# Feed-forward gate and up products: hi and lo activations interleaved in one tile, a 512-column matmul, and the low product combined on ScalarE and VectorE

A Trainium2 kernel in raw Bass, reviewed for correctness before it was run.

## The reference

~~~python
import jax, jax.numpy as jnp
from jax import lax
import numpy as np
D_MODEL = 1024
BATCH = 1
SEQ = 256
DEPTH = 2
CHUNK = 64
Q_BLOCK = 128
D_FF = 2816
EPS = 1e-6
MLA_HEADS = 8
MLA_NOPE = 64
MLA_ROPE = 32
MLA_QK = MLA_NOPE + MLA_ROPE
MLA_V = 64
Q_LORA = 256
KV_LORA = 128
ROPE_BASE = 10000.0
RWKV_HEADS = 8
RWKV_HEAD = 64
RWKV_W = RWKV_HEADS * RWKV_HEAD
DECAY_LORA = 64
A_LORA = 64
GATE_LORA = 160
GN_EPS = 64e-5
MLA_W = MLA_HEADS * MLA_V
MIX_W = MLA_W + RWKV_W
MLA_IN = Q_LORA + KV_LORA + MLA_ROPE
RWKV_SIZES = (RWKV_W, DECAY_LORA, RWKV_W, RWKV_W, A_LORA, GATE_LORA)
RWKV_IN = sum(RWKV_SIZES)
N_IN = MLA_IN + RWKV_IN
kernel_name = 'hybrid_mla_rwkv7_macaron_encoder'
f32 = jnp.float32
def _split(x, sizes):
    idx, acc = [], 0
    for s in sizes[:-1]:
        acc += s
        idx.append(acc)
    return jnp.split(x, idx, axis=-1)
def _rms_norm(x, g):
    xf = x.astype(f32)
    y = xf * lax.rsqrt(jnp.mean(xf * xf, axis=-1, keepdims=True) + EPS)
    return (y * g.astype(f32)).astype(x.dtype)
def _swiglu(h, w_gate, w_up, w_down):
    return (jax.nn.silu(h @ w_gate) * (h @ w_up)) @ w_down
def _rope_tables(seq):
    pos = jnp.arange(seq, dtype=f32)
    inv_freq = ROPE_BASE ** (-jnp.arange(0, MLA_ROPE, 2, dtype=f32) / MLA_ROPE)
    ang = pos[:, None] * inv_freq[None, :]
    return jnp.cos(ang)[None, :, None, :], jnp.sin(ang)[None, :, None, :]
def _rope_tail(x, cos, sin):
    nope, pe = x[..., :MLA_NOPE], x[..., MLA_NOPE:].astype(f32)
    half = MLA_ROPE // 2
    x1, x2 = pe[..., :half], pe[..., half:]
    rot = jnp.concatenate([x1 * cos - x2 * sin, x2 * cos + x1 * sin], axis=-1).astype(x.dtype)
    return jnp.concatenate([nope, rot], axis=-1)
def _chunk_causal_attention(q, k, v):
    B, S, H, Dq = q.shape
    Dv = v.shape[-1]
    nb = S // Q_BLOCK
    scale = MLA_QK ** -0.5
    qt = q.transpose(0, 2, 1, 3).reshape(B, H, nb, Q_BLOCK, Dq).transpose(2, 0, 1, 3, 4)
    kt = k.transpose(0, 2, 1, 3)
    vt = v.transpose(0, 2, 1, 3)
    key_chunk = jnp.arange(S) // CHUNK
    def block(args):
        qb, i = args
        s = jnp.einsum('bhqd,bhkd->bhqk', qb, kt).astype(f32) * scale
        q_chunk = (i * Q_BLOCK + jnp.arange(Q_BLOCK)) // CHUNK
        mask = key_chunk[None, :] <= q_chunk[:, None]
        s = jnp.where(mask[None, None], s, -jnp.inf)
        pr = jax.nn.softmax(s, axis=-1).astype(vt.dtype)
        return jnp.einsum('bhqk,bhkd->bhqd', pr, vt)
    o = lax.map(block, (qt, jnp.arange(nb)))
    return o.transpose(1, 0, 3, 2, 4).reshape(B, S, H * Dv)
def _mla(p, q_lat_norm, w_q_up, kv_lat_norm, w_kv_up, q_norm, k_norm, cos, sin):
    B, S, _ = p.shape
    q_lat, kv_lat, k_pe = _split(p, [Q_LORA, KV_LORA, MLA_ROPE])
    q = (_rms_norm(q_lat, q_lat_norm) @ w_q_up).reshape(B, S, MLA_HEADS, MLA_QK)
    kv = (_rms_norm(kv_lat, kv_lat_norm) @ w_kv_up).reshape(B, S, MLA_HEADS, MLA_NOPE + MLA_V)
    k_nope, v = kv[..., :MLA_NOPE], kv[..., MLA_NOPE:]
    k = jnp.concatenate([k_nope, jnp.broadcast_to(k_pe[:, :, None, :], (B, S, MLA_HEADS, MLA_ROPE))], axis=-1)
    q = _rope_tail(_rms_norm(q, q_norm), cos, sin)
    k = _rope_tail(_rms_norm(k, k_norm), cos, sin)
    return _chunk_causal_attention(q, k, v)
def _rwkv7(p, mu, w0, w2, a0, a2, g2, k_k, k_a, r_k, gn_gain, gn_bias):
    B, S, _ = p.shape
    prev = jnp.pad(p[:, :-1], ((0, 0), (1, 0), (0, 0)))
    p = p + mu * (prev - p)
    r, w_l, k, v, a_l, g_l = _split(p, list(RWKV_SIZES))
    w = -jax.nn.softplus(-(w0 + jnp.tanh(w_l) @ w2).astype(f32)) - 0.5
    decay = jnp.exp(-jnp.exp(w))
    a = jax.nn.sigmoid((a0 + a_l @ a2).astype(f32))
    g = jax.nn.sigmoid(g_l) @ g2
    def heads(t):
        return t.astype(f32).reshape(B, S, RWKV_HEADS, RWKV_HEAD)
    r, k, v, a, decay = heads(r), heads(k), heads(v), heads(a), heads(decay)
    kk = k * k_k.astype(f32).reshape(RWKV_HEADS, RWKV_HEAD)
    kk = kk / jnp.maximum(jnp.sqrt(jnp.sum(kk * kk, axis=-1, keepdims=True)), 1e-12)
    k = k * (1.0 + (a - 1.0) * k_a.astype(f32).reshape(RWKV_HEADS, RWKV_HEAD))
    xs = tuple(jnp.moveaxis(t, 1, 0) for t in (r, decay, k, v, -kk, kk * a))
    def step(state, inp):
        r_t, w_t, k_t, v_t, a_t, b_t = inp
        sa = jnp.einsum('bhvk,bhk->bhv', state, a_t)
        state = state * w_t[:, :, None, :] + sa[..., None] * b_t[:, :, None, :] + v_t[..., None] * k_t[:, :, None, :]
        return state, jnp.einsum('bhvk,bhk->bhv', state, r_t)
    state0 = jnp.zeros((B, RWKV_HEADS, RWKV_HEAD, RWKV_HEAD), f32)
    _, y = lax.scan(step, state0, xs)
    y = jnp.moveaxis(y, 0, 1)
    mean = jnp.mean(y, axis=-1, keepdims=True)
    var = jnp.mean((y - mean) ** 2, axis=-1, keepdims=True)
    y = ((y - mean) * lax.rsqrt(var + GN_EPS)).reshape(B, S, RWKV_W)
    y = y * gn_gain.astype(f32) + gn_bias.astype(f32)
    bonus = jnp.sum(r * k * r_k.astype(f32), axis=-1, keepdims=True) * v
    y = (y + bonus.reshape(B, S, RWKV_W)) * g.astype(f32)
    return y.astype(p.dtype)
def setup_inputs(seed: int = 0) -> dict:
    key = jax.random.key(seed)
    ks = jax.random.split(key, 40)
    cnt = [0]
    L = DEPTH
    def nxt():
        kk = ks[cnt[0]]
        cnt[0] += 1
        return kk
    def nrm(shape, scale):
        return jax.random.normal(nxt(), shape, jnp.float32) * scale
    def gain(shape):
        return 1.0 + nrm(shape, 0.05)
    def unif(shape, lo, hi):
        return jax.random.uniform(nxt(), shape, jnp.float32, lo, hi)
    return {
        'x': nrm((BATCH, SEQ, D_MODEL), 1.0),
        'ffn1_norm': gain((L, D_MODEL)),
        'ffn1_w_gate': nrm((L, D_MODEL, D_FF), D_MODEL ** -0.5),
        'ffn1_w_up': nrm((L, D_MODEL, D_FF), D_MODEL ** -0.5),
        'ffn1_w_down': nrm((L, D_FF, D_MODEL), D_FF ** -0.5),
        'mix_norm': gain((L, D_MODEL)),
        'w_in': nrm((L, D_MODEL, N_IN), D_MODEL ** -0.5),
        'q_lat_norm': gain((L, Q_LORA)),
        'w_q_up': nrm((L, Q_LORA, MLA_HEADS * MLA_QK), Q_LORA ** -0.5),
        'kv_lat_norm': gain((L, KV_LORA)),
        'w_kv_up': nrm((L, KV_LORA, MLA_HEADS * (MLA_NOPE + MLA_V)), KV_LORA ** -0.5),
        'q_norm': gain((L, MLA_QK)),
        'k_norm': gain((L, MLA_QK)),
        'shift_mu': unif((L, RWKV_IN), 0.0, 1.0),
        'w0': unif((L, RWKV_W), -4.0, 0.0),
        'w2': nrm((L, DECAY_LORA, RWKV_W), 0.5 * DECAY_LORA ** -0.5),
        'a0': nrm((L, RWKV_W), 0.1),
        'a2': nrm((L, A_LORA, RWKV_W), A_LORA ** -0.5),
        'g2': nrm((L, GATE_LORA, RWKV_W), GATE_LORA ** -0.5),
        'k_k': 0.85 + nrm((L, RWKV_W), 0.05),
        'k_a': gain((L, RWKV_W)),
        'r_k': nrm((L, RWKV_HEADS, RWKV_HEAD), 0.1),
        'gn_gain': gain((L, RWKV_W)),
        'gn_bias': nrm((L, RWKV_W), 0.02),
        'out_norm_mla': gain((L, MLA_W)),
        'out_norm_rwkv': gain((L, RWKV_W)),
        'w_out': nrm((L, MIX_W, D_MODEL), MIX_W ** -0.5),
        'ffn2_norm': gain((L, D_MODEL)),
        'ffn2_w_gate': nrm((L, D_MODEL, D_FF), D_MODEL ** -0.5),
        'ffn2_w_up': nrm((L, D_MODEL, D_FF), D_MODEL ** -0.5),
        'ffn2_w_down': nrm((L, D_FF, D_MODEL), D_FF ** -0.5),
    }
def reference(x, ffn1_norm, ffn1_w_gate, ffn1_w_up, ffn1_w_down, mix_norm, w_in,
              q_lat_norm, w_q_up, kv_lat_norm, w_kv_up, q_norm, k_norm,
              shift_mu, w0, w2, a0, a2, g2, k_k, k_a, r_k, gn_gain, gn_bias,
              out_norm_mla, out_norm_rwkv, w_out,
              ffn2_norm, ffn2_w_gate, ffn2_w_up, ffn2_w_down):
    S = x.shape[1]
    cos, sin = _rope_tables(S)
    for l in range(DEPTH):
        x = x + 0.5 * _swiglu(_rms_norm(x, ffn1_norm[l]), ffn1_w_gate[l], ffn1_w_up[l], ffn1_w_down[l])
        p = _rms_norm(x, mix_norm[l]) @ w_in[l]
        y_mla = _mla(p[..., :MLA_IN], q_lat_norm[l], w_q_up[l], kv_lat_norm[l], w_kv_up[l],
                     q_norm[l], k_norm[l], cos, sin)
        y_rwkv = _rwkv7(p[..., MLA_IN:], shift_mu[l], w0[l], w2[l], a0[l], a2[l], g2[l],
                        k_k[l], k_a[l], r_k[l], gn_gain[l], gn_bias[l])
        y = jnp.concatenate([_rms_norm(y_mla, out_norm_mla[l]), _rms_norm(y_rwkv, out_norm_rwkv[l])], axis=-1)
        x = x + y @ w_out[l]
        x = x + 0.5 * _swiglu(_rms_norm(x, ffn2_norm[l]), ffn2_w_gate[l], ffn2_w_up[l], ffn2_w_down[l])
    return x
_drawn_inputs = setup_inputs
def setup_inputs(seed=0):
    import zlib
    import numpy as np
    out = dict(_drawn_inputs(seed))
    spreads = {}
    factors = {'k_k': 2.86, 'gn_bias': 3.239, 'ffn2_norm': 2.701}
    for name, (base, spread) in spreads.items():
        noise = np.random.default_rng([zlib.crc32(name.encode()), seed]).standard_normal(out[name].shape)
        drawn = base * np.exp(spread * noise) if base else spread * noise
        out[name] = __import__('jax').numpy.asarray(drawn.astype(out[name].dtype))
    for name, factor in factors.items():
        out[name] = (out[name] * factor).astype(out[name].dtype)
    return out
~~~

## The kernel before

This version passed the check below.

Parts that the change does not touch are left out, as marked.

~~~python
from contextlib import ExitStack
import numpy as np
import concourse.bass as bass
from concourse import mybir
F32 = mybir.dt.float32
F32R = mybir.dt.float32r
BF16 = mybir.dt.bfloat16
I32 = mybir.dt.int32
ALU = mybir.AluOpType
ACT = mybir.ActivationFunctionType
AX_X = mybir.AxisListType.X
P = 128
SEQ, D, DEPTH, F = 256, 1024, 2, 2816
DT, FT = D // P, F // P
H, NOPE, ROPE, DV = 8, 64, 32, 64
QK = NOPE + ROPE
QL, KVL = 256, 128
RW, HEAD, C = 512, 64, 64
NC = SEQ // C
HP = RW // P
G = NC * HP
MLA_IN = QL + KVL + ROPE
O_R = MLA_IN
O_WL = O_R + RW
O_K = O_WL + 64
O_V = O_K + RW
O_AL = O_V + RW
O_GL = O_AL + 64
GLORA = 160
EPS, GN_EPS = 1e-6, 64e-5
DECAY = float(np.exp(-0.5))
SCALE = float(QK) ** -0.5
LEVELS = 5
NEG = -1e30
ROWS = [("ffn1_norm", "ffn1_norm", 0, 8), ("mix_norm", "mix_norm", 0, 8), ("ffn2_norm", "ffn2_norm", 0, 8),
# ... lines 36 to 42 left out
ROW = {}
# ... lines 44 to 47 left out
NROWS = _n
MU_N = ROW["mu_wa"] + 1 - ROW["mu_r"]
CONST = {}
# ... lines 51 to 55 left out
NCONST = _n
# ... lines 57 to 92 left out
RW_TILES = ["wa"] + [f"r{i}" for i in range(4)] + [f"k{i}" for i in range(4)] + [f"v{i}" for i in range(4)] + ["g0", "g1"]
LAT_TILES = ["q0", "q1", "kv"]
MIX_BLOCKS = RW_TILES + LAT_TILES + ["pe", "kvup", "qup0", "qup1"] + [f"out{i}" for i in range(8)]
FFN_BLOCKS = 3 * FT
LAYER_BLOCKS = 2 * FFN_BLOCKS + len(MIX_BLOCKS)
RING = 3
# ... lines 99 to 120 left out
def block_width(name):
    return 768 if name[:3] == "qup" else 1024
def ffn_order(eng, gate, up, down):
    gate(0, 0), up(0, 0), gate(1, 1), up(1, 1), down(0, 0)
    with eng.Fori(0, FT // 2 - 1) as i:
# ... lines 126 to 129 left out
LO, UP = slice(0, 64), slice(64, 128)
def newton(prefix):
    return [f"{prefix}_{s}" for s in ("shift", "seed") + tuple(f"{x}{i}" for i in range(3) for x in ("sq", "err", "y"))]
NORM_V = [f"lo{i}" for i in range(4)] + ["ms"] + newton("norm") + ["rcol", "row"]
NORM_A = [f"hi{i}" for i in range(4)] + ["sq"]
LV = range(1, LEVELS + 1)
# ... lines 136 to 141 left out
QK_STEPS = [["qkms"] + newton("qk"), ["qkn"], ["qkg"], ["rope_m0", "rope0"], ["rope_m1", "rope1"]]
Y_STEPS = [["yms"] + newton("ym"), ["ye0", "yg0"], ["yg1"], ["ylo0"]]
MIX_V = (["prm1", "prm", "omm", "half_wa", "one_k"] + NORM_V + shift_steps() + ["gs", "kkms"] + newton("kk") + ["kkw", "lat_copy", "a", "kk"]
# ... lines 145 to 157 left out
MIX_A = (NORM_A + [f"mu_{t}" for t in RW_TILES[:5]] + ["tanh_w"] + [f"mu_{t}" for t in RW_TILES[5:9]]
# ... lines 159 to 163 left out
MIX_P = (["prm1", "prm", "rb", "z", "a", "kkss", "kkb", "latss", "gup", "peT", "latb", "bsum"]
# ... lines 165 to 171 left out
         + ["mean", "var", "gvb", "rms", "sum0", "sum1", "sum2"])
def mu_col(tile):
    return {"wa": ("mu_wa", 0), "g0": ("mu_g", 0), "g1": ("mu_g2", 0)}.get(tile) or (f"mu_{tile[0]}", int(tile[1]))
def build(nc, x, par, w, consts, out):
    with ExitStack() as ctx:
        def sb(name, shape, dt=F32):
            return ctx.enter_context(nc.sbuf_tensor(name, shape, dt))
        def sem(name):
            return ctx.enter_context(nc.semaphore(name))
        bank = [ctx.enter_context(nc.psum_tensor(f"bank{i}", [P, 512], F32)) for i in range(8)]
        cst = sb("cst", [P, NCONST])
        rows1 = sb("rows1", [8, P])
        rows = sb("rows", [NROWS - 8, P])
        prm = sb("prm", [P, NROWS])
        omm = sb("omm", [P, MU_N])
        half = sb("half", [P, 12])
        qkgain = sb("qkgain", [P, 2, QK])
        xtok = sb("xtok", [P, 2, D])
        xhi = sb("xhi", [P, DT, SEQ], F32R)
        xlo = sb("xlo", [P, DT, SEQ], F32R)
        raw = sb("raw", [P, RING, 1024])
        whi = sb("whi", [P, RING, 1024], F32R)
        wlo = sb("wlo", [P, RING, 1024], F32R)
        hhi = sb("hhi", [P, 2, SEQ], F32R)
        hlo = sb("hlo", [P, 2, SEQ], F32R)
        root = sb("root", [P, 3, 32])
        R = sb("R", [P, SEQ])
        rcol = sb("rcol", [P, 2])
        scaled = sb("scaled", [P, 2, SEQ])
        ymr = sb("ymr", [P, 2])
        zeros = sb("zeros", [P, 512], BF16)
        E = sb("E", [P, G, C + 1])
        stat = sb("stat", [P, 256])
        shift = sb("shift", [P, 2, SEQ + 1])
        lora = sb("lora", [P, 3, SEQ])
        kpe = sb("kpe", [P, 2, ROPE])
        work = sb("work", [P, 16, 1024])
        gram = sb("gram", [P, 2, 2, G, C])
        tokens = sb("tokens", [P, 3, G, C])
        solved = sb("solved", [P, G, C])
        qk_sq = sb("qk_sq", [P, 3072])
        def unit(i, n=1):
            return work[:, i:i + n, :].rearrange("p u n -> p (u n)")
        def stacks(i):
# ... lines 216 to 221 left out
        AR = double(12)
        bC, kC = stacks(14), stacks(15)
        M1, M2 = (gram[:, i].rearrange("p s g i -> p g s i") for i in range(2))
        b_tok, k_tok, v_tok = (tokens[:, i] for i in range(3))
        tC, pC, uC = stacks(0), stacks(7), stacks(1)
        rec = unit(3).rearrange("p (s h i) -> p s h i", s=4, h=HP)
        yT, yN, ysc, scrap = unit(4), unit(5), unit(8), unit(8)
        lat = unit(3)[:, 0:768].rearrange("p (t n) -> p t n", t=3)
        lat_sq = unit(5)[:, 0:768].rearrange("p (t n) -> p t n", t=3)
        qk = unit(3, 3).rearrange("p (t s h d) -> p t s h d", t=2, s=2, h=H)
        rope = [lora[:, 0, :], lora[:, 1, :], lora[:, 2, :], scaled[:, 0, :]]
        qkT = [unit(u, 2).rearrange("p (h n) -> p h n", h=H) for u in (7, 0)]
        V = unit(6).rearrange("p (t h d) -> p t h d", t=2, h=H)
        prob = unit(3, 3)[:, 0:1536].rearrange("p (h k) -> p h k", h=4)
        probT = unit(3, 3)[:, 1536:3072].rearrange("p (m n) -> p m n", m=3)
        ymla = unit(9).rearrange("p (t n) -> p t n", t=2)
        ymT = unit(6).rearrange("p (f n) -> p f n", f=4)
        xsq = unit(3, 2).rearrange("p (t n) -> p t n", t=2)
        ft = unit(5).rearrange("p (s n) -> p s n", n=SEQ)
        gs = unit(6)[:, 0:512].rearrange("p (s n) -> p s n", n=SEQ)
        def con(name):
            lo, hi = CONST[name]
            return cst[:, lo:hi]
        ident = con("ident")
        def col(name, i=0):
            return prm[:, ROW[name] + i:ROW[name] + i + 1]
        const_in, rows1_in, rows_in, small_in, half_in = (sem(s) for s in ("const_in", "rows1_in",
                                                                                 "rows_in", "small_in",
                                                                                 "half_in"))
        x_in = [sem(f"x_in{i}") for i in range(2)]
        raw_in = [sem(f"raw_in{i}") for i in range(RING)]
        hi_ready = sem("hi_ready")
        lo_ready = sem("lo_ready")
        w_used = sem("w_used")
        x_ready = sem("x_ready")
        tanh_done, hhi_done, hlo_done = sem("tanh_done"), sem("hhi_done"), sem("hlo_done")
        h_steps = sem("h_steps")
        once = sem("once")
        x_turned, out_done = sem("x_turned"), sem("out_done")
        ffn_dve, ffn_act, ffn_pe = Steps(sem("ffn_dve"), NORM_V), Steps(sem("ffn_act"),
                                                                        NORM_A), Steps(sem("ffn_pe"),
                                                                                       ["rb", "sum0", "sum1", "sum2"])
        mix_dve, mix_act, mix_pe = Steps(sem("mix_dve"), MIX_V), Steps(sem("mix_act"),
                                                                       MIX_A), Steps(sem("mix_pe"), MIX_P)
        mix_pool = Steps(sem("mix_pool"), ["kk2", "r_c", "rrk", "rk"])
        ONCE = 4
        def quarter(phase, i):
            return (phase - 1) * 4 + (i + 1)
        def turned(phase, i):
            return phase * 4 + (i + 1)
        def mixed(l, name):
            return mix_block(l, name).number + (RING + 1)
        def x_quarter(i):
            return xtok[:, i % 2, 512 * (i // 2):512 * (i // 2 + 1)]
        def turn_bank(phase, t):
            b = ((5, 6, 7, 0), (4, 5, 6, 7), (0, 1, 2, 3))[phase % 3][t // 2]
            return bank[b][:, SEQ * (t % 2):SEQ * (t % 2 + 1)]
        def tile_done(l, which, kind, f):
            return ffn_block(l, which, kind, f).number + (RING + 1)
        block = ctx.enter_context(nc.Block())
# ... lines 282 to 306 left out
        def _(sp):
# ... lines 308 to 311 left out
            def load(b, dst, src):
                sp.wait_ge(lo_ready, b.number + 1)
                sp.dma_start(dst, src).then_inc(raw_in[b.slot], 16)
            def columns(src, l, first, n=P):
                return src[bass.ds(l, 1), :, bass.ds(first, n)].rearrange("a (t p) n -> p (a t) n", p=P)
            def in_slot(b, n=P):
# ... lines 318 to 332 left out
            def ffn_loads(l, which):
                wg, wu, wd = (w[f"ffn{which + 1}_w_{s}"] for s in ("gate", "up", "down"))
                def gate(f, parity):
                    b = ffn_block(l, which, "gate", f)
                    load(b, in_slot(b), columns(wg, l, f * P))
                    if isinstance(f, int) and f == 1 and which == 0:
                        parameter_rows(l)
                def up(f, parity):
                    b = ffn_block(l, which, "up", f)
                    load(b, in_slot(b), columns(wu, l, f * P))
                def down(f, parity):
                    b = ffn_block(l, which, "down", f)
                    load(b, raw[:, b.slot, :],
                         wd[bass.ds(l, 1), bass.ds(f * P, P), :].rearrange("a p n -> p (a n)"))
                ffn_order(sp, gate, up, down)
            def flat(name, l, lo=None, hi=None):
                v = w[name][bass.ds(l, 1)] if lo is None else w[name][bass.ds(l, 1), lo:hi]
                return v.rearrange("a p n -> p (a n)")
# ... lines 351 to 394 left out
        ROWS_IN, SMALL_IN = 16 * len(ROWS), 16 * 6
        @block.scalar
        def _(act):
            def split(b, width=1024, halves=None):
                act.wait_ge(raw_in[b.slot], b.fills * 16)
                if halves is not None:
                    act.wait_ge(half_in, halves * 16)
                act.wait_ge(w_used, b.number + 1)
                nc.scalar.activation(whi[:, b.slot, 0:width], raw[:, b.slot, 0:width],
                                     ACT.Copy).then_inc(hi_ready, 1)
            def norm(st, phase, gain, between):
                for i in range(4):
# ... lines 407 to 415 left out
                                               accum_out=stat[:, 192 + tt:193 + tt])
                ins.then_inc(st.sem, st.step("sq"))
            def ffn(l, which):
                rnd = l * 2 + which
                split(ffn_block(l, which, "gate", 0))
                split(ffn_block(l, which, "up", 0))
                if which == 0:
                    act.wait_ge(mix_dve.sem, mix_dve.at(l, "prm1"))
                norm(ffn_act, l * 3 + 2 * which, f"ffn{which + 1}_norm",
                     lambda: split(ffn_block(l, which, "gate", 1)))
                def gate(f, parity):
                    if not (isinstance(f, int) and f < 2):
                        split(ffn_block(l, which, "gate", f))
                def up(f, parity):
                    if not (isinstance(f, int) and f == 0):
                        split(ffn_block(l, which, "up", f))
                def down(f, parity):
                    tile = rnd * FT + f
                    act.wait_ge(h_steps, tile * 4 + 9)
                    nc.scalar.activation(ft[:, parity, :], gs[:, parity, :], ACT.Tanh,
                                         scale=0.5).then_inc(tanh_done, 1)
                    split(ffn_block(l, which, "down", f))
                    act.wait_ge(h_steps, tile * 4 + 12)
                    act.wait_ge(w_used, ffn_block(l, which, "up", 0).number + (f * 3 + 1))
                    nc.scalar.activation(hhi[:, parity, :], ft[:, 2 + parity, :], ACT.Copy).then_inc(hhi_done, 1)
                ffn_order(act, gate, up, down)
            def mixing(l):
                def ahead(i):
                    if i < len(MIX_BLOCKS):
                        split(mix_block(l, MIX_BLOCKS[i]), block_width(MIX_BLOCKS[i]),
                              {0: l * 2 + 1, Q0: l * 2 + 2}.get(i))
                Q0 = MIX_BLOCKS.index("q0")
                ahead(0), ahead(1)
                norm(mix_act, l * 3 + 1, "mix_norm", lambda: ahead(2))
                ahead(3)
                for i, t in enumerate(RW_TILES):
                    if i:
                        ahead(i + 3)
                    act.wait_ge(mix_dve.sem, mix_dve.at(l, f"pr_{t}"))
                    nc.scalar.activation(shift[:, i % 2, 1:SEQ + 1], scaled[:, i % 2, :], ACT.Copy,
                                         scale=col(*mu_col(t))).then_inc(mix_act.sem, mix_act.step(f"mu_{t}"))
# ... lines 457 to 485 left out
                ahead(len(RW_TILES) + 4), ahead(len(RW_TILES) + 5), ahead(len(RW_TILES) + 6)
                act.wait_ge(w_used, mixed(l, "pe"))
                act.wait_ge(mix_dve.sem, mix_dve.at(l, "sh_g1"))
                nc.scalar.activation(scaled[96:128, 1, :], bank[2][96:128, 0:SEQ],
                                     ACT.Copy).then_inc(mix_act.sem, mix_act.step("pe_T"))
                act.wait_ge(mix_pe.sem, mix_pe.at(l, "gup"))
                for j in range(2):
# ... lines 493 to 499 left out
                act.wait_ge(mix_dve.sem, mix_dve.at(l, "lat_n"))
                nc.scalar.activation(xhi[:, 0:3, :], lat, ACT.Copy).then_inc(mix_act.sem, mix_act.step("lat_hi"))
                for j in range(4):
                    act.wait_ge(mix_dve.sem, mix_dve.at(l, f"kn{j}"))
                    t, hf = j // 2, j % 2
                    nc.scalar.activation(V[:, t, 4 * hf:4 * hf + 4, :],
                                         bank[j][:].rearrange("p (h d) -> p h d", h=4)[:, :, NOPE:],
                                         ACT.Copy).then_inc(mix_act.sem, mix_act.step(f"v{j}"))
                act.wait_ge(mix_dve.sem, mix_dve.at(l, "qe3"))
                nc.scalar.activation(qk_sq[:], unit(3, 3), ACT.Square).then_inc(mix_act.sem, mix_act.step("qksq"))
                ahead(len(RW_TILES) + 7), ahead(len(RW_TILES) + 8), ahead(len(RW_TILES) + 9)
                for k in LV:
                    for b in range(2):
                        act.wait_ge(mix_pe.sem, mix_pe.at(l, f"p{k}_{b}"))
                        dst = solved[:, 8 * b:8 * b + 8, :] if k == LEVELS else pC[:, 8 * b:8 * b + 8, :]
                        nc.scalar.activation(dst, bank[2 + b][:].rearrange("p (g i) -> p g i", g=8),
                                             ACT.Copy).then_inc(mix_act.sem, mix_act.step(f"pc{k}_{b}"))
                    if k in (1, 2):
                        name, dst = (("tk", k_tok), ("tv", v_tok))[k - 1]
# ... lines 519 to 541 left out
                act.wait_ge(mix_dve.sem, mix_dve.at(l, "yg1"))
                nc.scalar.activation(xhi[:, 0:4, :], ymT, ACT.Copy).then_inc(mix_act.sem, mix_act.step("yhi0"))
                out0 = MIX_BLOCKS.index("out0")
                assert out0 == len(RW_TILES) + 7
                act.wait_ge(mix_dve.sem, mix_dve.at(l, "yc"))
                nc.scalar.activation(ysc, yT, ACT.Square).then_inc(mix_act.sem, mix_act.step("gsq"))
                ahead(out0 + 3), ahead(out0 + 4)
                act.wait_ge(mix_dve.sem, mix_dve.at(l, "gm"))
                for j in range(HP):
                    nc.scalar.activation(xhi[:, 4 + j, :], yN[:, SEQ * j:SEQ * (j + 1)], ACT.Copy,
                                         scale=col("out_norm_rwkv", j)).then_inc(mix_act.sem, mix_act.step(f"yhi{4 + j}"))
                nc.scalar.activation(ysc, yN, ACT.Square).then_inc(mix_act.sem, mix_act.step("rsq"))
                for i in range(out0 + 5, len(MIX_BLOCKS)):
                    ahead(i)
            act.wait_ge(once, ONCE)
            for l in range(DEPTH):
                ffn(l, 0)
                mixing(l)
                ffn(l, 1)
        @block.vector
        def _(dve):
            V_ = nc.vector
            dve.sem_inc(lo_ready, RING)
            dve.sem_inc(h_steps, 8)
            def split(b, width=1024):
                dve.wait_ge(hi_ready, b.number + 1)
                V_.tensor_tensor(wlo[:, b.slot, 0:width], raw[:, b.slot, 0:width],
                                 whi[:, b.slot, 0:width].bitcast(F32), ALU.subtract).then_inc(lo_ready, 1)
            def rsqrt(st, rnd, prefix, n, dst=None):
                v, y, t = (root[:, i, 0:n] for i in range(3))
                def did(name, ins):
                    ins.then_inc(st.sem, st.step(f"{prefix}_{name}"))
                    dve.wait_ge(st.sem, st.at(rnd, f"{prefix}_{name}"))
                did("shift", V_.tensor_scalar(t.bitcast(I32), v.bitcast(I32), 1, None, ALU.logical_shift_right))
                did("seed",
                    V_.tensor_scalar(y.bitcast(I32), t.bitcast(I32), -1.0, float(0x5F3759DF), ALU.mult,
                                     ALU.add))
                for i in range(3):
                    did(f"sq{i}", V_.tensor_tensor(t, y, y, ALU.mult))
                    did(f"err{i}", V_.scalar_tensor_tensor(t, t, -0.5, v, ALU.mult, ALU.mult))
                    did(f"y{i}", V_.scalar_tensor_tensor(dst if dst is not None and i == 2 else y, t, 1.5, y,
                                                         ALU.add, ALU.mult))
            def norm(st, sta, stp, rnd, phase, gain, b0, between, before_row, residual=None):
                if residual is not None:
                    for i in range(4):
                        residual(i)
                for i in range(4):
                    dve.wait_ge(sta.sem, sta.at(rnd, f"hi{i}"))
                    for t in (2 * i, 2 * i + 1):
                        ins = V_.scalar_tensor_tensor(xlo[:, t, :], turn_bank(phase, t), col(gain, t),
                                                      xhi[:, t, :].bitcast(F32), ALU.mult, ALU.subtract)
                    ins.then_inc(st.sem, st.step(f"lo{i}"))
                between()
                dve.wait_ge(sta.sem, sta.at(rnd, "sq"))
                V_.tensor_scalar(root[:, 0, 0:2], stat[:, 192:194], 1.0 / D, EPS, ALU.mult,
                                 ALU.add).then_inc(st.sem, st.step("ms"))
                dve.wait_ge(st.sem, st.at(rnd, "ms"))
                rsqrt(st, rnd, "norm", 2)
                before_row()
                V_.tensor_copy(rcol[:], root[:, 1, 0:2]).then_inc(st.sem, st.step("rcol"))
                dve.wait_ge(stp.sem, stp.at(rnd, "rb"))
                V_.tensor_copy(R[:], bank[b0][:, 0:SEQ]).then_inc(st.sem, st.step("row"))
                dve.wait_ge(st.sem, st.at(rnd, "row"))
            def parameters(l):
                dve.wait_ge(mix_pe.sem, mix_pe.at(l, "prm"))
                V_.tensor_copy(prm[:, 8:NROWS], bank[2][:, 0:NROWS - 8]).then_inc(mix_dve.sem, mix_dve.step("prm"))
                dve.wait_ge(mix_dve.sem, mix_dve.at(l, "prm"))
                m = ROW["mu_r"]
                V_.tensor_scalar(omm[:], prm[:, m:m + MU_N], -1.0, 1.0, ALU.mult, ALU.add).then_inc(mix_dve.sem, mix_dve.step("omm"))
                V_.tensor_scalar(half[:, 0:8], prm[:, ROW["w0"]:ROW["w0"] + 8], 0.5, None,
                                 ALU.mult).then_inc(mix_dve.sem, mix_dve.step("half_wa"))
                V_.tensor_scalar(half[:, 8:12], prm[:, ROW["k_a"]:ROW["k_a"] + 4], -1.0, 1.0, ALU.mult,
                                 ALU.add).then_inc(mix_dve.sem, mix_dve.step("one_k"))
            def ffn_residual(l, which):
                def quarter_of(i):
                    if i < 3:
                        dve.wait_ge(ffn_pe.sem, ffn_pe.at(l * 2 + which, f"sum{i}"))
                    else:
                        dve.wait_ge(w_used, tile_done(l, which, "down", FT - 1))
                    V_.scalar_tensor_tensor(x_quarter(i), bank[i][:], 0.25, x_quarter(i), ALU.mult,
                                            ALU.add).then_inc(x_ready, 1)
                return quarter_of
            def mix_residual(l):
                def quarter_of(i):
                    if i < 3:
                        dve.wait_ge(mix_pe.sem, mix_pe.at(l, f"sum{i}"))
                    else:
                        dve.wait_ge(w_used, mixed(l, "out7"))
                    V_.scalar_tensor_tensor(x_quarter(i), bank[4 + i][:], root[:, 1, i % 2:i % 2 + 1], x_quarter(i),
                                            ALU.mult, ALU.add).then_inc(x_ready, 1)
                return quarter_of
            def ffn(l, which):
                rnd = l * 2 + which
                split(ffn_block(l, which, "gate", 0))
                def between():
                    split(ffn_block(l, which, "up", 0))
                    split(ffn_block(l, which, "gate", 1))
                norm(ffn_dve, ffn_act, ffn_pe, rnd, l * 3 + 2 * which, f"ffn{which + 1}_norm", 0,
                     between, lambda: split(ffn_block(l, which, "up", 1)),
                     mix_residual(l) if which else ffn_residual(l - 1, 1) if l else None)
                if which == 0:
                    parameters(l)
                def gate(f, parity):
                    if not (isinstance(f, int) and f < 2):
                        split(ffn_block(l, which, "gate", f))
                def up(f, parity):
                    if not (isinstance(f, int) and f < 2):
                        split(ffn_block(l, which, "up", f))
                def down(f, parity):
                    tile = rnd * FT + f
                    g, u, t, h = bank[4 + parity], bank[6 + parity], ft[:, parity, :], ft[:, 2 + parity, :]
                    dve.wait_ge(w_used, tile_done(l, which, "gate", f))
                    V_.tensor_tensor(gs[:, parity, :], g[:, 0:SEQ], R[:], ALU.mult).then_inc(h_steps, 1)
                    dve.wait_ge(w_used, tile_done(l, which, "up", f))
                    V_.tensor_tensor(h, u[:, 0:SEQ], R[:], ALU.mult).then_inc(h_steps, 1)
                    dve.wait_ge(h_steps, tile * 4 + 10)
                    V_.tensor_tensor(h, h, gs[:, parity, :], ALU.mult).then_inc(h_steps, 1)
                    dve.wait_ge(tanh_done, tile + 1)
                    dve.wait_ge(h_steps, tile * 4 + 11)
                    V_.scalar_tensor_tensor(h, t, 1.0, h, ALU.add, ALU.mult).then_inc(h_steps, 1)
                    split(ffn_block(l, which, "down", f))
                    dve.wait_ge(hhi_done, tile + 1)
                    V_.tensor_tensor(hlo[:, parity, :], h, hhi[:, parity, :].bitcast(F32),
                                     ALU.subtract).then_inc(hlo_done, 1)
                ffn_order(dve, gate, up, down)
                if which == 0:
                    split(mix_block(l, MIX_BLOCKS[0]))
            def mixing(l):
                def ahead(i):
                    if i < len(MIX_BLOCKS):
                        split(mix_block(l, MIX_BLOCKS[i]), block_width(MIX_BLOCKS[i]))
                def tiles(v, j):
                    return v[:, SEQ * j:SEQ * (j + 1)]
                def chunked(v):
                    return v.rearrange("p (h c i) -> p c h i", h=HP, c=NC)
                def grouped(v):
                    return v.rearrange("p (c h) i -> p c h i", h=HP)
# ... lines 679 to 686 left out
                def scale(i):
                    if i >= 2:
                        dve.wait_ge(mix_dve.sem, mix_dve.at(l, f"sh_{RW_TILES[i - 2]}"))
                    dve.wait_ge(w_used, mixed(l, RW_TILES[i]))
                    V_.tensor_tensor(scaled[:, i % 2, :], bank[i % 4][:, 0:SEQ], R[:],
                                     ALU.mult).then_inc(mix_dve.sem, mix_dve.step(f"pr_{RW_TILES[i]}"))
                scale(0)
                for i, t in enumerate(RW_TILES):
# ... lines 695 to 701 left out
                    V_.scalar_tensor_tensor(dest[t], scaled[:, i % 2, :], omm[:, m:m + 1],
                                            shift[:, i % 2, 0:SEQ], ALU.mult, ALU.add).then_inc(mix_dve.sem, mix_dve.step(f"sh_{t}"))
                    if t == "k3":
                        dve.wait_ge(mix_dve.sem, mix_dve.at(l, "sh_k3"))
# ... lines 706 to 708 left out
                    if t == "v0":
                        dve.wait_ge(mix_act.sem, mix_act.at(l, "tz"))
                        V_.tensor_scalar(zl, zl, -DECAY / 2, -DECAY / 2, ALU.mult,
                                         ALU.add).then_inc(mix_dve.sem, mix_dve.step("lw"))
                    if t == "v2":
                        dve.wait_ge(mix_dve.sem, mix_dve.at(l, "lw"))
# ... lines 715 to 719 left out
                V_.tensor_scalar(lora[:, 1:3, :], lora[:, 1:3, :], 0.5, 0.5, ALU.mult,
                                 ALU.add).then_inc(mix_dve.sem, mix_dve.step("gs"))
                ahead(len(RW_TILES) + 3)
                dve.wait_ge(mix_pe.sem, mix_pe.at(l, "kkss"))
                V_.tensor_scalar(root[:, 0, 0:16], bank[4][:, 0:16], 1e-24, None, ALU.max).then_inc(mix_dve.sem, mix_dve.step("kkms"))
                dve.wait_ge(mix_dve.sem, mix_dve.at(l, "kkms"))
                rsqrt(mix_dve, l, "kk", 16)
                V_.tensor_copy(sc.rearrange("p (g i) -> p g i", g=16),
                               root[:, 1, 0:16].unsqueeze(2).to_broadcast((P, 16, 64))).then_inc(mix_dve.sem, mix_dve.step("kkw"))
                dve.wait_ge(mix_dve.sem, mix_dve.at(l, "lc"))
                dve.wait_ge(w_used, mixed(l, "kv"))
                for j in range(3):
                    ins = V_.tensor_tensor(lat[:, j, :], bank[(len(RW_TILES) + j) % 4][:, 0:SEQ], R[:],
                                           ALU.mult)
                ins.then_inc(mix_dve.sem, mix_dve.step("lat_copy"))
                dve.wait_ge(mix_act.sem, mix_act.at(l, "ta"))
                V_.tensor_scalar(ta, ta, 0.5, 0.5, ALU.mult, ALU.add).then_inc(mix_dve.sem, mix_dve.step("a"))
                dve.wait_ge(mix_pe.sem, mix_pe.at(l, "kkb"))
                for b in range(2):
# ... lines 739 to 990 left out
                dve.wait_ge(mix_dve.sem, mix_dve.at(l, "gg"))
                V_.tensor_tensor(yN, yN, bonus, ALU.add).then_inc(mix_dve.sem, mix_dve.step("gb"))
                dve.wait_ge(mix_dve.sem, mix_dve.at(l, "gb"))
                V_.tensor_tensor(yN, yN, gT, ALU.mult).then_inc(mix_dve.sem, mix_dve.step("gm"))
                ahead(out0 + 4)
                for j in range(HP):
                    dve.wait_ge(mix_act.sem, mix_act.at(l, f"yhi{4 + j}"))
                    V_.scalar_tensor_tensor(xlo[:, 4 + j, :], tiles(yN, j), col("out_norm_rwkv", j),
                                            xhi[:, 4 + j, :].bitcast(F32), ALU.mult,
                                            ALU.subtract).then_inc(mix_dve.sem, mix_dve.step(f"ylo{4 + j}"))
                dve.wait_ge(w_used, mixed(l, "out3"))
                for i in range(4):
                    V_.scalar_tensor_tensor(x_quarter(i), bank[i][:], ymr[:, i % 2:i % 2 + 1], x_quarter(i), ALU.mult,
                                            ALU.add).then_inc(mix_dve.sem, mix_dve.step(f"resm{i}"))
                ahead(out0 + 5)
                dve.wait_ge(mix_pe.sem, mix_pe.at(l, "rms"))
                V_.tensor_scalar(root[:, 0, 0:2], bank[0][:, 0:2], 1.0 / RW, EPS, ALU.mult,
                                 ALU.add).then_inc(mix_dve.sem, mix_dve.step("rms"))
                dve.wait_ge(mix_dve.sem, mix_dve.at(l, "rms"))
                rsqrt(mix_dve, l, "rms", 2)
# ... lines 1011 to 1023 left out
        def _(pe):
# ... lines 1025 to 1049 left out
            def spread_heads(b0):
# ... lines 1051 to 1053 left out
                return ins
            def norm_rows(st, stv, rnd, b0):
                pe.wait_ge(stv.sem, stv.at(rnd, "norm_y2"))
                for n in range(2):
                    ins = spread_rows(bank[b0][:, P * n:P * (n + 1)], n)
                ins.then_inc(st.sem, st.step("rb"))
            def keep_clock(b, n):
                for _ in range(n):
                    mm(bank[b][:], zeros[:, 0:P], zeros[:], start=True, stop=True)
            def split_ready(b):
                pe.wait_ge(lo_ready, b.number + (RING + 1))
            def column_tile(b, out, wait=None):
                for t in range(DT):
                    if wait is not None and t % 2 == 0:
                        wait(t // 2)
                    s = slice(P * t, P * (t + 1))
                    ins = three(out, whi[:, b.slot, s], wlo[:, b.slot, s], xhi[:, t, :], xlo[:, t, :], t == 0,
                                t == DT - 1)
                return ins
            def ffn(l, which):
                rnd = l * 2 + which
                turn_x(l * 3 + 2 * which)
                def gate(f, parity):
                    first = isinstance(f, int) and f == 0
                    b = ffn_block(l, which, "gate", f)
                    split_ready(b)
                    pe.wait_ge(h_steps, (rnd * FT + f) * 4 + 2)
                    def low_ready(i):
                        pe.wait_ge(ffn_dve.sem, ffn_dve.at(rnd, f"lo{i}"))
                    column_tile(b, bank[4 + parity][:, 0:SEQ], low_ready if first else None).then_inc(w_used, 1)
                    if isinstance(f, int) and f == 1:
                        norm_rows(ffn_pe, ffn_dve, rnd, 0)
                        if which == 0:
                            pe.wait_ge(rows_in, l * ROWS_IN + ROWS_IN)
                            turn(bank[2][:, 0:NROWS - 8], rows[:]).then_inc(mix_pe.sem, mix_pe.step("prm"))
                def up(f, parity):
                    b = ffn_block(l, which, "up", f)
                    split_ready(b)
                    column_tile(b, bank[6 + parity][:, 0:SEQ]).then_inc(w_used, 1)
                def down(f, parity):
                    first, last = isinstance(f, int) and f == 0, isinstance(f, int) and f == FT - 1
                    b = ffn_block(l, which, "down", f)
                    split_ready(b)
                    if first:
                        pe.wait_ge(ffn_dve.sem, ffn_dve.at(rnd, "row"))
                        if which == 0:
                            pe.wait_ge(mix_dve.sem, mix_dve.at(l, "prm"))
                    pe.wait_ge(hlo_done, (rnd * FT + f) + 1)
                    if last and which and l + 1 < DEPTH:
                        first_gains(l + 1)
                    for q in range(4):
                        n, s = slice(P * (q % 2), P * (q % 2 + 1)), slice(512 * (q // 2), 512 * (q // 2 + 1))
                        ins = three(bank[q][:], hhi[:, parity, n], hlo[:, parity, n], whi[:, b.slot, s],
                                    wlo[:, b.slot, s], first, last, skip_group_check=True)
                        if last and q < 3:
                            ins.then_inc(ffn_pe.sem, ffn_pe.step(f"sum{q}"))
                    ins.then_inc(w_used, 1)
                ffn_order(pe, gate, up, down)
            def mixing(l):
# ... lines 1113 to 1119 left out
                for i, t in enumerate(tiles):
# ... lines 1121 to 1124 left out
                    for kt in range(DT):
# ... lines 1126 to 1128 left out
                        ins = three(out, whi[:, b.slot, s], wlo[:, b.slot, s], xhi[:, kt, :], xlo[:, kt, :],
                                    kt == 0, kt == DT - 1)
                    ins.then_inc(w_used, 1)
                    if t == "r1":
                        norm_rows(mix_pe, mix_dve, l, 7)
# ... lines 1134 to 1152 left out
                ins = column_tile(b, bank[2][:, 0:SEQ])
                ins.then_inc(w_used, 1)
                pe.wait_ge(mix_act.sem, mix_act.at(l, "lat_sq"))
                one = con("ones")[:, 0:1]
# ... lines 1157 to 1161 left out
                ins.then_inc(mix_pe.sem, mix_pe.step("latss"))
                pe.wait_ge(mix_dve.sem, mix_dve.at(l, "gs"))
                for j in range(4):
                    o = bank[4 + j // 2][:, SEQ * (j % 2):SEQ * (j % 2 + 1)]
# ... lines 1166 to 1396 left out
_VECTORS = ['ffn1_norm', 'mix_norm', 'q_lat_norm', 'kv_lat_norm', 'q_norm', 'k_norm', 'shift_mu', 'w0', 'a0',
            'k_k', 'k_a', 'r_k', 'gn_gain', 'gn_bias', 'out_norm_mla', 'out_norm_rwkv', 'ffn2_norm']
_WEIGHTS = ['ffn1_w_gate', 'ffn1_w_up', 'ffn1_w_down', 'w_in', 'w_q_up', 'w_kv_up', 'w2', 'a2', 'g2', 'w_out',
            'ffn2_w_gate', 'ffn2_w_up', 'ffn2_w_down']
def kernel(**inputs):
# ... lines 1402 to 1405 left out
    for name in ['x'] + _VECTORS + _WEIGHTS:
        a = np.ascontiguousarray(inputs[name])
        arrays[f"in_{name}_dram"] = a
        aps[name] = nc.dram_tensor(f"in_{name}_dram", a.shape, mybir.dt.from_np(a.dtype),
                                   kind="ExternalInput").ap()
    arrays["in_consts_dram"] = shape_constants()
    consts = nc.dram_tensor("in_consts_dram", (P, NCONST), F32, kind="ExternalInput").ap()
    out = nc.dram_tensor("out_0_dram", (1, SEQ, D), F32, kind="ExternalOutput").ap()
# ... lines 1414 to 1417 left out
~~~

## The change

The gate and up projections split each fp32 product into three F32R matmuls that share the stationary operands `whi` and `wlo`. The change stores `xhi` and `xlo` side by side in `x2`, so that one 512-column matmul with `whi` produces hi·hi in the lower half of a PSUM bank and hi·lo in the upper half. A second matmul with `wlo` adds lo·hi to the lower half. ScalarE copies the upper half to `lows`, and VectorE adds the two halves before the existing multiply by `R`, which saves one matmul per K tile.

~~~diff
--- before.py
+++ after.py
@@ -186,10 +186,10 @@
         omm = sb("omm", [P, MU_N])
         half = sb("half", [P, 12])
         qkgain = sb("qkgain", [P, 2, QK])
         xtok = sb("xtok", [P, 2, D])
-        xhi = sb("xhi", [P, DT, SEQ], F32R)
-        xlo = sb("xlo", [P, DT, SEQ], F32R)
+        x2 = sb("x2", [P, DT, 2, SEQ], F32R)
+        xhi, xlo = x2[:, :, 0, :], x2[:, :, 1, :]
         raw = sb("raw", [P, RING, 1024])
         whi = sb("whi", [P, RING, 1024], F32R)
         wlo = sb("wlo", [P, RING, 1024], F32R)
         hhi = sb("hhi", [P, 2, SEQ], F32R)
@@ -237,8 +237,9 @@
         ymla = unit(9).rearrange("p (t n) -> p t n", t=2)
         ymT = unit(6).rearrange("p (f n) -> p f n", f=4)
         xsq = unit(3, 2).rearrange("p (t n) -> p t n", t=2)
         ft = unit(5).rearrange("p (s n) -> p s n", n=SEQ)
+        lows = unit(2).rearrange("p (s k n) -> p s k n", s=2, k=2)
         gs = unit(6)[:, 0:512].rearrange("p (s n) -> p s n", n=SEQ)
         def con(name):
             lo, hi = CONST[name]
             return cst[:, lo:hi]
@@ -255,8 +256,9 @@
         w_used = sem("w_used")
         x_ready = sem("x_ready")
         tanh_done, hhi_done, hlo_done = sem("tanh_done"), sem("hhi_done"), sem("hlo_done")
         h_steps = sem("h_steps")
+        low_copied = sem("low_copied")
         once = sem("once")
         x_turned, out_done = sem("x_turned"), sem("out_done")
         ffn_dve, ffn_act, ffn_pe = Steps(sem("ffn_dve"), NORM_V), Steps(sem("ffn_act"),
                                                                         NORM_A), Steps(sem("ffn_pe"),
@@ -430,13 +432,18 @@
                     if not (isinstance(f, int) and f == 0):
                         split(ffn_block(l, which, "up", f))
                 def down(f, parity):
                     tile = rnd * FT + f
-                    act.wait_ge(h_steps, tile * 4 + 9)
+                    act.wait_ge(h_steps, tile * 6 + 3)
+                    for i, kind in enumerate(("gate", "up")):
+                        act.wait_ge(w_used, tile_done(l, which, kind, f))
+                        nc.scalar.activation(lows[:, parity, i, :], bank[4 + 2 * i + parity][:, SEQ:2 * SEQ],
+                                             ACT.Copy).then_inc(low_copied, 1)
+                    act.wait_ge(h_steps, tile * 6 + 14)
                     nc.scalar.activation(ft[:, parity, :], gs[:, parity, :], ACT.Tanh,
                                          scale=0.5).then_inc(tanh_done, 1)
                     split(ffn_block(l, which, "down", f))
-                    act.wait_ge(h_steps, tile * 4 + 12)
+                    act.wait_ge(h_steps, tile * 6 + 18)
                     act.wait_ge(w_used, ffn_block(l, which, "up", 0).number + (f * 3 + 1))
                     nc.scalar.activation(hhi[:, parity, :], ft[:, 2 + parity, :], ACT.Copy).then_inc(hhi_done, 1)
                 ffn_order(act, gate, up, down)
             def mixing(l):
@@ -561,9 +568,9 @@
         @block.vector
         def _(dve):
             V_ = nc.vector
             dve.sem_inc(lo_ready, RING)
-            dve.sem_inc(h_steps, 8)
+            dve.sem_inc(h_steps, 12)
             def split(b, width=1024):
                 dve.wait_ge(hi_ready, b.number + 1)
                 V_.tensor_tensor(wlo[:, b.slot, 0:width], raw[:, b.slot, 0:width],
                                  whi[:, b.slot, 0:width].bitcast(F32), ALU.subtract).then_inc(lo_ready, 1)
@@ -649,16 +656,20 @@
                         split(ffn_block(l, which, "up", f))
                 def down(f, parity):
                     tile = rnd * FT + f
                     g, u, t, h = bank[4 + parity], bank[6 + parity], ft[:, parity, :], ft[:, 2 + parity, :]
-                    dve.wait_ge(w_used, tile_done(l, which, "gate", f))
-                    V_.tensor_tensor(gs[:, parity, :], g[:, 0:SEQ], R[:], ALU.mult).then_inc(h_steps, 1)
-                    dve.wait_ge(w_used, tile_done(l, which, "up", f))
-                    V_.tensor_tensor(h, u[:, 0:SEQ], R[:], ALU.mult).then_inc(h_steps, 1)
-                    dve.wait_ge(h_steps, tile * 4 + 10)
+                    dve.wait_ge(low_copied, tile * 2 + 1)
+                    V_.tensor_tensor(gs[:, parity, :], g[:, 0:SEQ], lows[:, parity, 0, :], ALU.add).then_inc(h_steps, 1)
+                    dve.wait_ge(h_steps, tile * 6 + 13)
+                    V_.tensor_tensor(gs[:, parity, :], gs[:, parity, :], R[:], ALU.mult).then_inc(h_steps, 1)
+                    dve.wait_ge(low_copied, tile * 2 + 2)
+                    V_.tensor_tensor(h, u[:, 0:SEQ], lows[:, parity, 1, :], ALU.add).then_inc(h_steps, 1)
+                    dve.wait_ge(h_steps, tile * 6 + 15)
+                    V_.tensor_tensor(h, h, R[:], ALU.mult).then_inc(h_steps, 1)
+                    dve.wait_ge(h_steps, tile * 6 + 16)
                     V_.tensor_tensor(h, h, gs[:, parity, :], ALU.mult).then_inc(h_steps, 1)
                     dve.wait_ge(tanh_done, tile + 1)
-                    dve.wait_ge(h_steps, tile * 4 + 11)
+                    dve.wait_ge(h_steps, tile * 6 + 17)
                     V_.scalar_tensor_tensor(h, t, 1.0, h, ALU.add, ALU.mult).then_inc(h_steps, 1)
                     split(ffn_block(l, which, "down", f))
                     dve.wait_ge(hhi_done, tile + 1)
                     V_.tensor_tensor(hlo[:, parity, :], h, hhi[:, parity, :].bitcast(F32),
@@ -1069,28 +1080,38 @@
                     s = slice(P * t, P * (t + 1))
                     ins = three(out, whi[:, b.slot, s], wlo[:, b.slot, s], xhi[:, t, :], xlo[:, t, :], t == 0,
                                 t == DT - 1)
                 return ins
+            def wide_tile(b, out, wait=None):
+                for t in range(DT):
+                    if wait is not None and t % 2 == 0:
+                        wait(t // 2)
+                    s = slice(P * t, P * (t + 1))
+                    mm(out[:], whi[:, b.slot, s], x2[:, t].rearrange("p s n -> p (s n)"), start=t == 0,
+                       stop=t == DT - 1, skip_group_check=True)
+                    ins = mm(out[:, 0:SEQ], wlo[:, b.slot, s], xhi[:, t, :], start=False, stop=t == DT - 1,
+                             skip_group_check=True)
+                return ins
             def ffn(l, which):
                 rnd = l * 2 + which
                 turn_x(l * 3 + 2 * which)
                 def gate(f, parity):
                     first = isinstance(f, int) and f == 0
                     b = ffn_block(l, which, "gate", f)
                     split_ready(b)
-                    pe.wait_ge(h_steps, (rnd * FT + f) * 4 + 2)
+                    pe.wait_ge(h_steps, (rnd * FT + f) * 6 + 3)
                     def low_ready(i):
                         pe.wait_ge(ffn_dve.sem, ffn_dve.at(rnd, f"lo{i}"))
-                    column_tile(b, bank[4 + parity][:, 0:SEQ], low_ready if first else None).then_inc(w_used, 1)
+                    wide_tile(b, bank[4 + parity], low_ready if first else None).then_inc(w_used, 1)
                     if isinstance(f, int) and f == 1:
                         norm_rows(ffn_pe, ffn_dve, rnd, 0)
                         if which == 0:
                             pe.wait_ge(rows_in, l * ROWS_IN + ROWS_IN)
                             turn(bank[2][:, 0:NROWS - 8], rows[:]).then_inc(mix_pe.sem, mix_pe.step("prm"))
                 def up(f, parity):
                     b = ffn_block(l, which, "up", f)
                     split_ready(b)
-                    column_tile(b, bank[6 + parity][:, 0:SEQ]).then_inc(w_used, 1)
+                    wide_tile(b, bank[6 + parity]).then_inc(w_used, 1)
                 def down(f, parity):
                     first, last = isinstance(f, int) and f == 0, isinstance(f, int) and f == FT - 1
                     b = ffn_block(l, which, "down", f)
                     split_ready(b)
~~~

## The check

The check is the build for the chip, then a run in the instruction-level simulator with its race detector on. The run must end, and the outputs must be finite and agree with the reference within bounds. The ways it can end:

A. it passes
B. a data race: two accesses to the same memory (SBUF, PSUM or DRAM) that nothing orders, a PSUM bank conflict among them
C. a semaphore race: a wait that different increments can meet, or an increment or clear that is not ordered with a wait and can change what the wait sees
D. deadlock or hang: instructions wait on each other for ever, whether the build finds the cycle, the simulator stops, or the run times out
E. NaN or inf turns up in an output or on the way
F. wrong values: finite, but they differ from the reference by more than the check allows
G. a read of memory that was never written or still holds another tile's data, or an access out of bounds
H. the build refuses the kernel: no space, an operand or instruction that the hardware rules do not allow, or a check of the builder such as low-precision accumulation
I. the chip stops the program with an error

## The review, before the run

**Step counts on `h_steps`.** VectorE now starts it at 12 and adds six per tile, so tile t's steps end at 6t+13 through 6t+18.
- The tanh waits for 6t+14, which is `gs*R`.
- The product `h*gs` waits for 6t+16, the following step for 6t+17, and the `hhi` copy for 6t+18.
- The in-place multiplies wait for 6t+13 and 6t+15, each the step just before.
- Every visible user was renumbered, and only VectorE increments the semaphore.

**Reuse two tiles later.** Tile t-2 starts from 6t, so 6t+3 is its third step, the read of the up bank and of `lows[..., 1, :]`.
- ScalarE waits for `tile * 6 + 3` before it overwrites `lows[:, parity]`. Both reads of that half are then done.
- PE waits for `(rnd * FT + f) * 6 + 3` before gate. VectorE's reads of banks 4+parity and 6+parity are then done. ScalarE's reads are done too, because steps 1 and 3 follow `low_copied`.
- Tiles 0 and 1 wait for 3 and 9 against an initial 12.

**`low_copied`.** Only ScalarE increments it, twice per tile. VectorE waits for 2t+1 and 2t+2, so the numbers match.

**PSUM banks.** ScalarE reads the upper half after `tile_done` for that block, when PE has finished. VectorE reads the lower half only after the matching copy, so they never share a bank at once. While ScalarE copies bank 6+parity, VectorE is in bank 4+parity. The transposes in banks 5, 6, 7 and 0 are read before gate 0 ends, since its `low_ready` covers lo0 to lo3. `mix_residual` reads banks 4 to 7 before lo0.

**Accumulation.** At t = 0 the wide matmul has `start=True`, which clears and writes all 512 columns. The PSUM page of the Trainium skill gives the whole bank as the cleared region, so exactly one start per bank is right. The narrow matmul then adds to columns 0:256. It also adds after the wide one's last `stop`, but stop changes no bits and `skip_group_check=True` is set. The 512 fp32 columns fit one bank.

**Deadlock.** At down(f) ScalarE has already split gate and up of f+1. Its new waits need only gate f and up f used, both ahead of down(f) on PE. VectorE needs `low_copied` from that same point. PE's gate f+2 needs step 3 of tile f. There is no cycle, including tile 0, where up 1 is split in `before_row`, and the last down after the loop.

**Layout.** `x2` takes the space of the two old tiles. `x2[:, t]` merges to 512 contiguous columns. The visible users slice `xhi[:, t, :]` or 3-D ranges, which work on a strided view. A hidden merge of t and n would fail at build, but gains are applied per t, so one is unlikely.

**Scratch `unit(2)`.** `ft` is unit 5, `gs` half of unit 6 and `xsq` units 3 and 4, so `lows` is clear of visible feed-forward scratch. Its 2·2·256 elements fill the unit exactly. In mixing, units 0 and 1 are reused by `qkT`, `tC` and `uC`, while unit 2 appears in no shown alias. That would fit a mixing value which must live longer, such as v. Such a value is written only after the residual and norm, which depend on the last tile's `hlo_done`. Its readers finish before the next gate 0. A small weight load sent into unit 2 during the feed-forward would race, and those DMA destinations are not shown.

**In-place buffers.** `h` and `gs` are rewritten only after VectorE waited for `hhi_done` and `tanh_done` of tile t-2. `R` is ordered by "row".

**Numerics.** The same three products are summed in another order. No tensor_tensor has two PSUM inputs.

Least trust: `lows = unit(2)`, because the aliases and small loads of `work` are partly hidden.

A 0.86, B 0.05, C 0.01, D 0.02, E 0.01, F 0.02, G 0.01, H 0.02, I 0.00

Forecast: A

## The result

The version passed the check. It also gave the right result on a Trainium2 chip.

## Which parts matter

Each of these was run through the same check:

- the change without its part at lines 434 to 438 (from `act.wait_ge(h_steps, tile * 4 + 9)`) of the kernel before: read memory that it had not written, or went out of bounds ("RuntimeError: Attempt to read data for sbuf tensor work (id: 31) accessed memory that's uninitialized")
- the change without its part at lines 1080 to 1092 (from `pe.wait_ge(h_steps, (rnd * FT + f) * 4 + 2)`) of the kernel before: read memory that it had not written, or went out of bounds ("RuntimeError: Attempt to read data for psum tensor bank4 (id: 5) accessed memory that's uninitialized")

## Why

The two left-out runs show that the change fails without its ScalarE part and without its PE part. The remaining orderings follow from the code and from a pass with the race detector on.

**The upper half of each bank.** `mm(out[:], whi[:, b.slot, s], x2[:, t].rearrange("p s n -> p (s n)"), start=t == 0, ...)` fills all 512 columns, and ScalarE copies `[:, SEQ:2 * SEQ]` only after `tile_done`. With the PE part left out, gate and up returned to `column_tile`, which writes columns 0:256. The run then stopped on an uninitialised read of `bank4`.

That bank fits the first copy. `down(0, 0)` has parity 0, so gate reads `bank[4 + 0 + 0]`. `turn_bank(0, t)` uses banks 5, 6, 7 and 0, so bank 4's upper half had no writer there.

**One start per bank.** The wide matmul alone has `start=t == 0`; the narrow one has `start=False` and adds `wlo` times `xhi` to columns 0:256. The PSUM page of the Trainium skill says a first matmul's clear covers the whole 2 KiB bank. A start on the narrow matmul at t = 0 would overwrite the hi·hi sum in columns 0:256 and clear the upper half's bits. The next wide matmul would then overwrite that half's partial sum (not run).

**The step numbers.** VectorE starts `h_steps` at 12 and makes six steps per tile, so tile t ends its steps at 6t+13 to 6t+18. The tanh waits for 6t+14, after `gs` was multiplied by `R`.

With lines 434 to 438 left out, the old wait returns. At tile 0 it asks for 9, which the initial 12 already meets. `low_copied` is also never raised, so VectorE cannot write `gs`. The message names `work`, which holds `gs`, and the early tanh read of `gs` is the reading that fits.

Leaving the start at 8 would also have broken it. PE's gate 1 waits for 9 before it sends `rb`, VectorE waits for `rb` in its norm before step one, and no printed line of another engine raises the semaphore from 8, so both would wait for ever (not run).

**Reuse two tiles later.** For tile t, `6t + 3` is the third step of tile t-2, the read of the up bank and of `lows[:, parity, 1, :]`. ScalarE waits for it before refilling `lows`, and PE waits for it in gate before rewriting bank 4+parity. `up` has no such wait of its own, but it follows gate on PE, so bank 6+parity is covered too. ScalarE's copies are covered because steps one and three follow `low_copied`. With `+ 2` in gate, that wait alone would no longer cover VectorE's read of the up bank. In the printed order VectorE also splits gate 2 after `down(0, 0)`, so `split_ready` may order that read as well (not run).

**ScalarE and VectorE on one bank.** VectorE reads the lower half of gate after `tile * 2 + 1` and of up after `tile * 2 + 2`. Each value marks the end of ScalarE's copy from that same bank.

**Transposed tiles and residual.** In gate 0 PE waits for lo0 to lo3, and up 0 comes later on PE, so VectorE's reads of the turned tiles in banks 5 to 7 finish before the wide writes reach those banks. `mix_residual` reads banks 4 to 7 before lo0 on VectorE.

**Not settled.** Which other values live in `unit(2)` is not fully visible. The pass with the race detector speaks against an unordered access there, but no run isolates it. No run moved a wait by one.

## On a chip

This version also gave the right result on a Trainium2 chip, so nothing stayed open for that run. The check counts a PSUM bank conflict as a data race, and it found none. The PSUM page of the Trainium skill says that on the chip two engines meeting in one bank and quadrant raise a collision error and can get wrong data. Here the semaphore waits in the printed code keep ScalarE, VectorE and PE apart in the gate and up banks 4 to 7.

## The review in hindsight

The forecast was right. The deciding steps were the count "tile t's steps end at 6t+13 through 6t+18", applied to every visible waiter, and the reading of `6t+3` as the third step of tile t-2 for both `lows` and the banks. "Exactly one start per bank is right" closed the accumulation question.

The review named `lows = unit(2)` as the place of least trust, and the passing run found no fault there. Its guess that unit 2 holds "a mixing value which must live longer, such as v" was not needed and remains unproved.

One step was stated more firmly than shown: "A hidden merge of t and n would fail at build" has no line or run behind it.

The review lists the transposes only for banks 5, 6, 7 and 0. For the second feed-forward the phase is `l * 3 + 2`, so `turn_bank` gives banks 0 to 3, which the wide tiles never write. That case is clear of the wide writes, but it was not counted.

## What to carry to other kernels

When a change adds steps to a shared counter, recompute the initial value and every wait on it. A stale wait can be met at once, and here the run with the old ScalarE part read memory nobody had written. When a matmul is widened to fill a whole PSUM bank, check that its writer and its new reader change together and that, among the matmuls that accumulate there together, only the first one issued carries the start, since the clear covers the whole bank on the quadrants written.
